# A change to a kernel

A Trainium2 kernel in raw Bass. Each change is traced through the code before it is run; then its result is given, and at the end why.

## The inputs

From the reference program:

~~~python
D_MODEL = 1024
BATCH = 1
SEQ = 256
DEPTH = 1
N_MIXERS = 2
ATT_HEADS = 8
ATT_HEAD_DIM = D_MODEL // ATT_HEADS
MOBA_BLOCK = 256
MOBA_TOPK = 3
MOBA_QUERY_CHUNK = 32
MLSTM_HEADS = 8
MLSTM_DV = D_MODEL // MLSTM_HEADS
MLSTM_DQK = MLSTM_DV // 2
MLSTM_CHUNK = 64
GATE_SOFTCAP = 15.0
D_FF = 4 * D_MODEL
RMS_EPS = 1e-6
N_ATTN_LAYERS = (DEPTH + N_MIXERS - 1) // N_MIXERS
N_MLSTM_LAYERS = DEPTH // N_MIXERS
DEPTH_2 = 2
CHUNK = 64
Q_BLOCK = 128
HEAD_DIM = 64
CONV_WIDTH = D_MODEL // 2
LRU_WIDTH = D_MODEL // 2
CONV_GROUPS = CONV_WIDTH // HEAD_DIM
LRU_HEADS = LRU_WIDTH // HEAD_DIM
SHORT_CONV_K = 3
LRU_CONV_K = 4
RG_C = 8.0
SB_HEADS = D_MODEL // HEAD_DIM
D_FF_2 = ((8 * D_MODEL // 3 + 255) // 256) * 256
N_MOD = 6
EPS = 1e-6
_drawn_inputs = setup_inputs
def setup_inputs(seed=0):
    out = dict(first_inputs(seed))
    for name, value in second_inputs(seed + 1).items():
        if name != "x":
            out[name + "_2"] = value
    return out
def setup_inputs(seed=0):
    import zlib
    import numpy as np
    out = dict(_drawn_inputs(seed))
    spreads = {}
    factors = {'l0_ada_b_2': 2.716,
     'l0_mix_norm_2': 8.0,
     'l0_conv_b_b_2': 64.0,
     'l0_rg_a_w_2': 3.487,
     'l0_rg_a_b_2': 64.0,
     'l0_rg_x_b_2': 64.0,
     'l0_ffn_norm_2': 64.0,
     'l1_ada_b_2': 4.141,
     'l1_mix_norm_2': 64.0,
     'l1_q_norm_2': 64.0,
     'l1_k_norm_2': 64.0,
     'l1_ffn_norm_2': 64.0,
     'l1_w_qkv_2': 2.669,
     'l1_w_out_2': 2.672}
    for name, (base, spread) in spreads.items():
        noise = np.random.default_rng([zlib.crc32(name.encode()), seed]).standard_normal(out[name].shape)
        drawn = base * np.exp(spread * noise) if base else spread * noise
        out[name] = __import__('jax').numpy.asarray(drawn.astype(out[name].dtype))
    for name, factor in factors.items():
        out[name] = (out[name] * factor).astype(out[name].dtype)
    return out
~~~

## The kernel

This version passes the check below. Parts that the changes do not touch are left out, as marked.

~~~python
from contextlib import ExitStack
import concourse.bass as bass
from concourse import mybir
F32 = mybir.dt.float32
F32R = mybir.dt.float32r
ALU = mybir.AluOpType
ACT = mybir.ActivationFunctionType
AX = mybir.AxisListType
P = 128
TOK = 256
NT = TOK // P
D = 1024
KB = D // P
CH = 512
HALF = 256
UNIT = 2048
# ... lines 17 to 33 left out
U_QKV1 = 0
U_WO1 = U_QKV1 + 12
U_MLP = U_WO1 + 4
U_WIN = U_MLP + 4 * NJ_MLP
U_WOUT0 = U_WIN + 10
U_SG0 = U_WOUT0 + 4
U_QKV2 = U_SG0 + 3 * NJ_SG
U_WOUT1 = U_QKV2 + 12
U_SG1 = U_WOUT1 + 4
U_END = U_SG1 + 3 * NJ_SG
R_CONV_A, R_CONV_B, R_CONV_BIAS, R_RG_A, R_RG_X, R_LAMBDA, N_ROWS = 0, 3, 7, 8, 9, 10, 11
def steps(text):
    return [(s[0], int(s[1:])) for s in text.split()]
ATT_STEPS = steps("""L1 U0 H2 L2 U1 H3 E0 L3 U2 H4 T0 L4 U3 H5 L5 E1 X0 G0 G1 U4 H6 L6 Y0 U5 H7 E2 S0 L7 G2 G3 G4 U6 H8 A0 S1 L8
    U7 H9 E3 L9 W0 A1 S2 U8 H10 W1 G5 L10 A2 S3 G6 U9 H11 E4 W2 L11 A3 S4 G7 U10 H12 W3 G8 L12 A4 S5 G9
    U11 E5 A5 W4 S6 V0 V1 V2 V3 S7 W5 H13 L13 A6 A7 G10 G11 U12 W6 W7 V4 V5 V6 V7 H14 L14 G12 U13 H15 J30 G13 J31 G14
    G15 U14 H16 L16 U15""")
STICK_STEPS = steps("""H4 L4 H5 L5 Q0 R0 N0 H6 L6 H7 L7 P4 H8 L8 P5 T0 B0 H9 L9 P6 H10 L10 P7 Q1 R1 N1 H11 L11 P8 H12 L12
    P9 T1 B1 H13 L13 P10 H14 L14 P11 Q2 R2 N2 H15 L15 P12 H16 L16 P13 T2 B2 H17 L17 P14 H18 L18 P15 Q3 R3 N3 H19
# ... lines 53 to 59 stand in the diff
ADA_ORDER = tuple(range(12)), (0, 1, 2, 3, 4, 5, 8, 9, 6, 7, 10, 11)
QKV_CHUNKS = (0, 2, 1, 3, 4, 5)
WIN_CHUNKS = (4, 3, 1, 2, 0)
OUT_LO_FIRST = ((0, 0), (1, 0), (0, 1), (1, 1))
OUT_HI_FIRST = ((0, 1), (1, 1), (0, 0), (1, 0))
def plus(base, i, per):
    return base if i is None else i * per + base
def block_program(nc, a, out):
    ctx = ExitStack()
    with ctx:
        def sb(name, shape, dt=F32):
            return ctx.enter_context(nc.sbuf_tensor(name, shape, dt))
        def ps(name, shape):
            return ctx.enter_context(nc.psum_tensor(name, shape, F32))
        def sem(name):
            return ctx.enter_context(nc.semaphore(name))
        w_raw = sb("w_raw", [P, SLOTS, PART])
        w_hi = sb("w_hi", [P, SLOTS, PART], F32R)
        w_lo = sb("w_lo", [P, SLOTS, PART], F32R)
# ... lines 79 to 84 left out
        aT_hi, aT_lo = aT[:, 0, :, :], aT[:, 1, :, :]
        hT_hi = sb("hT_hi", [P, 4, TOK], F32R)
# ... lines 87 to 98 left out
        sums = sb("sums", [P, 2])
# ... lines 100 to 118 left out
        SH_M, G_M, GATE_M, SH_F, G_F, GATE_F = (mod[:, c * D:(c + 1) * D] for c in range(6))
# ... lines 120 to 156 left out
        last_h = aT_hi[:, 0:4, :], aT_lo[:, 0:4, :]
# ... lines 158 to 163 left out
        def out_pairs(n):
# ... lines 165 to 167 left out
            return ub[:, n - 2, :].rearrange("p (b n) -> p b n", n=TOK), aT_hi[:, b, :], aT_lo[:, b, :]
        def sum_bank(m):
            if m in (18, 19):
                return acc[:, 2 + m % 2, :]
            if m < 8:
                return (tp[:, 1, :] if m < 4 else acc[:, 1, :], ub[:, 0, :], ub[:, 1, :], acc[:, 2, :])[m % 4]
            return (tp if m < 12 else ub)[:, m % 2, :]
        def flat(h):
            return h.rearrange("p b n -> p (b n)")
        apart = {2 * u + 1: tuple(flat(part) for part in pair) for u, pair in (
            (U_WO1 + 2, (hT_hi[:, :, :], hT_lo[:, :, :])),
            (U_WIN - 2, (aT_hi[:, 4:KB, :], aT_lo[:, 4:KB, :])),
            (U_WOUT0 + 2, (aT_hi[:, 4:KB, :], aT_lo[:, 4:KB, :])),
            (U_QKV2 - 1, (aT_hi[:, 4:KB, :], aT_lo[:, 4:KB, :])),
            (U_WOUT1 + 2, (aT_hi[:, 0:4, :], aT_lo[:, 0:4, :])))}
        before_in_slot = {v + SLOTS: v - SLOTS for v in apart}
        before_in_slot.update({2 * U_QKV2 + 1: 2 * U_QKV2 - 5, 2 * U_QKV2 + 3: 2 * U_QKV2 - 3})
        def slot_of(v):
            return (v + 2 * (v % 2) * (v > 2 * U_QKV2)) % SLOTS
        def rounded_part(v):
            return apart[v][0] if v in apart else w_hi[:, slot_of(v), :]
# ... lines 189 to 194 stand in the diff
            return banks.rearrange("p a (b n) -> p a b n", n=TOK)
        def blocks_of(banks):
            return banks.rearrange("p a (b n) -> p b a n", n=TOK)
        NORMS_T = 3, 5
        def norm_banks(k, t):
            if k in NORMS_T:
                return [acc[:, 2 * t, :], acc[:, 2 * t + 1, :]]
            if k == 1:
                return [acc[:, 0, :], acc[:, 1, :]]
            if k == 2:
                return [tp[:, 0, :], tp[:, 1, :]]
            return [ub[:, 0, :], ub[:, 1, :]] if t else [tp[:, 0, :], tp[:, 1, :]]
        x_loaded = [sem("x_loaded0"), sem("x_loaded1")]
        rows_loaded = sem("rows_loaded")
        small_loaded = sem("small_loaded")
        gain_spread = sem("gain_spread")
        gain_loaded = [sem(f"gain_loaded{n}") for n in range(8)]
        w_loaded = [sem(f"w_loaded{n}") for n in range(SLOTS)]
        hi_done = sem("hi_done")
        lo_done = sem("lo_done")
        w_used = sem("w_used")
# ... lines 216 to 223 left out
        ada_used = sem("ada_used")
        ada_sum = sem("ada_sum")
        ada_out = sem("ada_out")
        ada_hi = sem("ada_hi")
        ada_lo = sem("ada_lo")
# ... lines 229 to 328 left out
        def parts_to(u, i=None, per=0):
            return plus(2 * u, i, 2 * per)
# ... lines 331 to 334 left out
        def _(sp):
# ... lines 336 to 361 left out
            def load_ada(slot, rb, cols_of, before=None, i=None, per=0):
                if before is not None:
                    sp.wait_ge(ada_used, plus(before, i, per))
# ... lines 365 to 476 left out
            project_out(U_WOUT1, w_out1, OUT_LO_FIRST)
# ... lines 478 to 485 left out
        def _(pool):
# ... lines 487 to 497 left out
            def row_rstd(tiles=(0, 1)):
                for t in tiles:
                    n_rstd[0] += 1
                    pool.wait_ge(sq_done, n_rstd[0])
                    chained(pool.tensor_scalar(var[:, t:t + 1], sums[:, t:t + 1], 1.0 / D, EPS, ALU.mult, ALU.add))
# ... lines 503 to 525 left out
            for lo, n, q0 in ((0, P, 0), (P, TOK, P)):
                part = neg_dist[:, lo:lo + n]
                pool.affine_select(out=part, in_=part, compare_op=ALU.is_ge, fill=NEG, base=q0,
                                   pattern=[[-1, n]], channel_multiplier=1).then_inc(consts, 1)
            for step, n in ATT_STEPS:
                if step == "E" and n < 3:
                    start_sums(0, n)
            pool.wait_ge(o_ready, HEADS)
            pool.wait_ge(mix_used, 11)
            start_sums(1, 0, mod_next)
            half_var(0, 0)
            half_var(1, 0)
            half_var(0, 0)
            half_var(1, 0)
            half_var(0, 0)
            half_var(0, 0)
            half_var(1, 1)
            half_var(1, 0)
            row_rstd()
# ... lines 545 to 550 stand in the diff
            for last in (P - 1, SC - 1, SC + P - 1):
                pool.memset(stick_new[:, last:last + 1], 1.0).then_inc(new_sticks, 1)
            row_rstd()
            for q in range(2):
                c = slice(q * HALF, (q + 1) * HALF)
                pool.wait_ge(last_gated, q + 1)
                pool.tensor_tensor(x[:, 1, c], x[:, 1, c], xn[:, 1, c], ALU.add).then_inc(last_added, 1)
        @block.scalar
        def _(act):
            n_chain = [0]
            def chained(ins):
                n_chain[0] += 1
                ins.then_inc(act_chain, 1)
                act.wait_ge(act_chain, n_chain[0])
            def split_hi(u, i=None, per=0):
                if u >= U_END:
                    return
                for v in range(2 * u, 2 * u + 2):
                    split_part(v, i, per)
# ... lines 570 to 580 left out
            def row_square(t, src):
                n_sq[0] += 1
                act.activation(squares[:, t, :], src, ACT.Square, accum_out=sums[:, t:t + 1]).then_inc(sq_done, 1)
# ... lines 584 to 609 left out
            def norm_hi(k, t):
                for g in range(2):
                    act.wait_ge(nT_done, 4 * k + 2 * t + g + 1)
                    act.activation(aT_hi[:, 4 * g:4 * g + 4, t * P:(t + 1) * P],
                                   norm_banks(k, t)[g].rearrange("p (b n) -> p b n", n=P), ACT.Copy).then_inc(n_hi, 1)
            def ada_parts(layer, n0, n1):
                for n in range(n0, n1):
# ... lines 617 to 621 left out
                    act.activation(dst, sum_bank(12 * layer + n), ACT.Copy).then_inc(ada_out, 1)
            def copy_chunk(u, bank, ct):
                act.wait_ge(w_used, parts_to(u + 2))
# ... lines 625 to 627 left out
            def copy_features(u, bank, dst, b):
                act.wait_ge(w_used, parts_to(u + 2))
# ... lines 630 to 634 left out
            def copy_v(u, n):
                act.wait_ge(w_used, parts_to(u + 2))
                act.activation(vtok[:, 0, n * CH:(n + 1) * CH], acc[:, 2 * n, :], ACT.Copy).then_inc(v_a, 1)
            act.dma_start(gain[0:1, 0, :], gains[0].rearrange("(a n) -> a n", a=1)).then_inc(gain_loaded[0], 16)
            def first_norm(u):
# ... lines 640 to 642 left out
                for t in range(NT):
# ... lines 644 to 646 left out
                    chained(act.activation(log_var[:, t:t + 1], sums[:, t:t + 1], ACT.Ln, scale=1.0 / D, bias=eps[:, 0:1]))
# ... lines 648 to 652 left out
            def rounded(dst, src):
                act.activation(dst[0], src, ACT.Copy).then_inc(ada_hi, 1)
            for step, n in ATT_STEPS:
# ... lines 656 to 683 left out
                elif step == "V":
                    act.wait_ge(o_ready, n + 1)
                    act.activation(aT_hi[:, n, :], o_bank[n][:, 0:TOK], ACT.Copy).then_inc(o_hi, 1)
            def mlp_norm(u):
# ... lines 688 to 693 left out
                act.wait_ge(w_used, parts_to(u - 1))
# ... lines 695 to 714 left out
            def mlp_first(u):
                ada_parts(0, 2, 4)
                split_hi(u + 2)
                act.wait_ge(w_used, parts_to(u + 2))
# ... lines 719 to 723 left out
            def mlp_slice(u, j, i=None):
                split_hi(u + 2, i, 8)
                act.wait_ge(w_used, parts_to(u + 1, i, 8))
# ... lines 727 to 729 left out
                act.wait_ge(w_used, parts_to(u + 2, i, 8))
# ... lines 731 to 744 left out
                act.wait_ge(w_used, parts_to(u + 4, i, 8))
# ... lines 746 to 754 left out
            def win_norm(u):
# ... lines 756 to 766 left out
                act.wait_ge(w_used, parts_to(u))
# ... lines 768 to 783 left out
            for step, n in LRU_STEPS:
                if step == "H":
                    split_hi(U_WIN + n)
                elif step == "B":
                    if n == 6:
                        act.wait_ge(ada_used, 22)
# ... lines 790 to 793 left out
                elif step == "X":
                    if n == 0:
                        act.wait_ge(ada_used, 22)
                    else:
                        act.wait_ge(ada_sum, 10)
                    rounded(hT_sums, (G_F, GATE_F)[n])
                elif step == "W":
                    ada_parts(0, 10, 12)
                elif step == "E" and n == 1:
                    act.wait_ge(w_used, parts_to(U_WIN + 4))
# ... lines 804 to 809 left out
                elif step == "E":
                    act.wait_ge(w_used, parts_to(U_WIN + 2 * n + 2))
# ... lines 812 to 847 left out
                elif step == "Z" and n == 0:
                    act.wait_ge(lru_ya, 1)
                    act.activation(aT_hi[:, 0:LB, :], conv_a, ACT.Copy).then_inc(y_hi, 1)
            norm(U_SG0, 1, (0, 0, 2, 4))
            def swiglu(layer):
# ... lines 853 to 856 left out
                def first():
                    split_hi(u + 2)
                    act.wait_ge(w_used, parts_to(u + 2))
# ... lines 860 to 864 left out
                def one(v, j, i=None):
# ... lines 866 to 868 left out
                    act.wait_ge(w_used, parts_to(v + 1, i, 6))
                    act.wait_ge(act_h, plus(j0 + j, i, 2))
                    act.activation(sg_gate, ub[:, :, TOK:], ACT.Copy).then_inc(g_rest, 1)
                    split_part(2 * v + 5, i, 6)
                    act.wait_ge(g_sum, plus(g0 + j, i, 2))
                    act.wait_ge(h_ready, plus(j0 + j, i, 2))
                    act.activation(sg_silu, sg_gate, ACT.Silu).then_inc(act_h, 1)
                    split_part(2 * v + 6, i, 6)
                    act.wait_ge(w_used, parts_to(v + 2, i, 6))
                    act.activation(sg_up, tp[:, :, TOK:], ACT.Copy).then_inc(u_rest, 1)
                    split_part(2 * v + 7, i, 6)
                    hi(j, i)
                    if i is None and j == NJ_SG - 1:
                        return
                    split_part(2 * v + 8, i, 6)
                first()
                one(u + 2, 1)
                with act.Fori(0, (NJ_SG - 3) // 2) as i:
                    for q in range(2):
                        one(u + 5 + 3 * q, 2 + q, i)
# ... lines 889 to 894 stand in the diff
            for step, n in STICK_STEPS:
                if step == "H":
                    split_part(2 * U_QKV2 + n)
                elif step == "Q":
                    act.wait_ge(w_used, parts_to(U_QKV2 + 2 * n + 2))
                    if n >= 1:
                        act.wait_ge(qk_ss_done, n)
                    act.activation(qk_sq, acc[:, 2 * (n % 2):2 * (n % 2) + 2, :].rearrange("p t (h d) -> p (t h) d", d=SB_DH),
                                   ACT.Square).then_inc(qk_sq_done, 1)
                elif step == "N":
                    act.wait_ge(qk_ss_done, n + 1)
                    chained(act.activation(qk_rstd[:, :], qk_ss[:, :], ACT.Ln, scale=1.0 / SB_DH, bias=eps[:, 0:1]))
                    act.activation(qk_rstd[:, :], qk_rstd[:, :], ACT.Exp, scale=-0.5).then_inc(qk_rstd_done, 1)
                    if n == 3:
                        act.preload_act_table_set("sigmoid_and_others")
                elif step == "E":
                    copy_v(U_QKV2 + 2 * n, n - 4)
                elif step == "B":
                    copy_T(qkT, T0["qkv2"] + n, 4 * QKV_CHUNKS[n], qk_gain[:, n % 2:n % 2 + 1])
                elif step == "G":
                    act.wait_ge(z_masked, n + 1)
                    if n >= 1:
                        act.wait_ge(z_left, n)
                    z = ub[:, :, 0:SC]
                    act.activation(stick_keep.rearrange("p (h n) -> p h n", h=2), z, ACT.Sigmoid,
                                   scale=-SB_DH ** -0.5).then_inc(z_keep, 1)
                    if n >= 2:
                        act.wait_ge(wT_ready, n - 1)
                    act.activation(stick_w[:, n % 2, :].rearrange("p (h n) -> p h n", h=2), z, ACT.Sigmoid,
                                   scale=SB_DH ** -0.5).then_inc(z_beta, 1)
                elif step == "C":
                    act.wait_ge(wT_ready, n + 1)
                    act.activation(stick_wT[:, 2 * n:2 * n + 2, :], tp[:, :, 0:SC], ACT.Copy).then_inc(wT_copied, 1)
                elif step == "O":
# ... lines 929 to 934 stand in the diff
        def _(dve):
            n_chain = [0]
            def chained(ins):
                n_chain[0] += 1
                ins.then_inc(dve_chain, 1)
                dve.wait_ge(dve_chain, n_chain[0])
            def split_lo(u, i=None, per=0):
                if u >= U_END:
                    return
                for v in range(2 * u, 2 * u + 2):
                    split_part(v, i, per)
            def split_part(v, i=None, per=0):
                dve.wait_ge(hi_done, hi_count(v, i, per))
                dve.tensor_tensor(rest_part(v), w_raw[:, v % SLOTS, :], rounded_part(v).bitcast(F32),
                                  ALU.subtract).then_inc(lo_done, 1)
            def splits(u0, u1):
                for u in range(u0, u1):
                    split_lo(u)
            def bank_lo(dst, hi, bank):
                return dve.tensor_tensor(dst, bank, hi.bitcast(F32), ALU.subtract)
# ... lines 955 to 957 left out
            def norm_rows(t, g, shift, out=0):
# ... lines 959 to 961 left out
                for g in range(2):
                    if out:
                        dve.wait_ge(ada_out, out + g + 1)
# ... lines 965 to 967 left out
            def norm_lo(t, q):
                k = n_norm[0]
                n_norm[0] += t * q
                dve.wait_ge(n_hi, 4 * k + 2 * t + q + 1)
                part = (slice(None), slice(4 * q, 4 * q + 4), slice(t * P, (t + 1) * P))
                bank_lo(aT_lo[part], aT_hi[part], norm_banks(k, t)[q].rearrange("p (b n) -> p b n", n=P)).then_inc(n_lo, 1)
# ... lines 974 to 983 left out
            def mlp_norm(u, g_post, g):
# ... lines 985 to 995 left out
                dve.wait_ge(w_used, parts_to(u))
# ... lines 997 to 1004 left out
                norm_lo(0, 0)
                norm_lo(0, 1)
# ... lines 1007 to 1010 left out
                norm_lo(1, 0)
                norm_lo(1, 1)
            def win_norm(u, g_post, g, shift):
# ... lines 1014 to 1034 left out
                norm_lo(0, 0)
                residual(1)
                norm_lo(0, 1)
# ... lines 1038 to 1040 left out
                norm_lo(1, 0)
                norm_lo(1, 1)
# ... lines 1043 to 1045 left out
            def gate(t, g, n=None):
                part = columns(n)
                chained(dve.tensor_tensor(xn[:, t, part], acc_tile(t)[:, part], g[:, part], ALU.mult))
            def add_gated(t, n=None):
                part = columns(n)
                return dve.tensor_tensor(x[:, t, part], x[:, t, part], xn[:, t, part], ALU.add)
            def gated(t, g, n=None):
# ... lines 1053 to 1061 left out
            def gated_out(n, u_end, g_mod):
                dve.wait_ge(w_used, parts_to(u_end - 1))
                chained(gated(1, g_mod, 1))
                dve.wait_ge(half_done, n)
                gated(0, g_mod, 0).then_inc(x_ready, 1)
                dve.wait_ge(tile0_done, n + 1)
                gated(0, g_mod, 1).then_inc(x_ready, 1)
# ... lines 1069 to 1074 left out
                dve.wait_ge(w_used, parts_to(u_end))
                chained(gated_quarter(3, g_mod))
                added_quarter(3).then_inc(x_ready, 1)
            def gated_norm(n, u_end, g_mod, g, shift):
                dve.wait_ge(half_done, n)
                gated(0, g_mod, 0)
                dve.wait_ge(tile0_done, n + 1)
                gated(0, g_mod, 1).then_inc(x_ready, 1)
# ... lines 1083 to 1087 left out
                dve.wait_ge(w_used, parts_to(u_end))
# ... lines 1089 to 1093 left out
                norm_lo(0, 0)
                norm_lo(0, 1)
                norm_rows(1, g, shift)
                split_part(2 * u_end + 2)
                norm_lo(1, 0)
                norm_lo(1, 1)
                split_part(2 * u_end + 3)
            def gated_norm_halves(n, u_end, g_mod, g, shift, out):
                split_part(2 * u_end)
                dve.wait_ge(tile0_first, n // 2 + 1)
                gated(0, g_mod, 0)
                if out:
                    split_part(2 * u_end + 1)
                dve.wait_ge(tile0_done, n + 1)
                gated(0, g_mod, 1).then_inc(x_ready, 1)
                dve.wait_ge(x_ready, 2 * n + 1)
                norm_scale(0, g)
                dve.wait_ge(w_used, parts_to(u_end - 1))
                gated(1, g_mod, 0)
                norm_rows(0, g, shift, out)
                if not out:
# ... lines 1115 to 1124 stand in the diff
                split_part(2 * u_end + 3)
                norm_lo(1, 1)
            def ada(slot, loads, third, col, before, i=None, per=0, step=0, src=None, dst=None):
                dve.wait_ge(ada_loaded[slot], plus(16 * loads, i, 16 * step))
                if before:
                    dve.wait_ge(ada_used, plus(before, i, per))
                part = mod[:, third * UNIT:(third + 1) * UNIT] if dst is None else dst
                dve.scalar_tensor_tensor(part, ada_slot[slot] if src is None else src, silu_c[:, bass.ds(col, 1)], part,
                                         ALU.mult, ALU.add).then_inc(ada_used, 1)
            def ada_mix(n):
                if n == 0:
                    dve.wait_ge(cols_done, 2)
                    dve.wait_ge(ada_bias, 16 * 3)
                dve.wait_ge(mix_loaded[n % 6], 16 * (n // 6 + 1))
                if n >= 2:
                    dve.wait_ge(mix_used, n - 1)
                part = mod[:, n % 2 * D:(n % 2 + 1) * D]
                dve.scalar_tensor_tensor(part, mix_slot[n % 6], silu_c[:, n // 2:n // 2 + 1], part,
                                         ALU.mult, ALU.add).then_inc(mix_used, 1)
            n_rests = [0]
            def rounded_rest(dst, src):
                n_rests[0] += 1
                dve.wait_ge(ada_hi, n_rests[0])
                dve.tensor_tensor(dst[1], src, dst[0].bitcast(F32), ALU.subtract).then_inc(ada_lo, 1)
            def ada_gain(layer, c, out):
                dve.wait_ge(ada_out, out)
                g = 4 + 2 * layer + (c == 4)
                dve.wait_ge(gain_loaded[g], 16)
                part = mod[:, c * D:(c + 1) * D]
                dve.scalar_tensor_tensor(part, part, 1.0, gain[:, g % 4, :], ALU.add, ALU.mult).then_inc(ada_gain_done, 1)
            def copy_chunk(u, bank, ct):
                dve.wait_ge(w_used, parts_to(u + 2))
# ... lines 1157 to 1159 left out
            def copy_features(u, bank, dst, b):
                dve.wait_ge(w_used, parts_to(u + 2))
# ... lines 1162 to 1166 left out
            def copy_v(u, n):
                dve.wait_ge(w_used, parts_to(u + 2))
                dve.tensor_copy(vtok[:, 1, n * CH:(n + 1) * CH], acc[:, 2 * n + 1, :]).then_inc(v_v, 1)
            for t in range(NT):
# ... lines 1171 to 1178 left out
                norm_lo(t, 0)
                norm_lo(t, 1)
# ... lines 1181 to 1213 left out
            for step, n in ATT_STEPS:
# ... lines 1215 to 1236 left out
                elif step == "V":
                    dve.wait_ge(o_hi, n + 1)
                    bank_lo(aT_lo[:, n, :], aT_hi[:, n, :], o_bank[n][:, 0:TOK]).then_inc(o_lo, 1)
# ... lines 1240 to 1258 left out
            def mlp_sum(j, h, i=None):
                part = gbuf[:, 2 * h:2 * h + 2, :]
                dve.wait_ge(m_rest, plus(2 * j + h - 1, i, 4))
                dve.tensor_tensor(part, part, (ub, tp)[h][:, :, 0:TOK], ALU.add).then_inc(m_sum, 1)
# ... lines 1263 to 1323 left out
            for step, n in LRU_STEPS:
# ... lines 1325 to 1334 left out
                elif step == "X":
                    rounded_rest(hT_sums, (G_F, GATE_F)[n])
                elif step == "F":
                    for m in (8, 9):
                        dve.wait_ge(ada_sum, m + 1)
                        dve.tensor_copy(mod[:, m * CH:(m + 1) * CH], sum_bank(m)).then_inc(ada_out, 1)
                elif step == "I":
                    dve.wait_ge(ada_out, 10)
# ... lines 1343 to 1355 left out
                elif step == "K":
# ... lines 1357 to 1372 left out
                elif step == "R":
                    dve.wait_ge(lru_yb, 1)
                    dve.wait_ge(y_hi, 1)
                    dve.tensor_tensor(hT_lo[:, :, :], lru_h, hT_hi[:, :, :].bitcast(F32),
                                      ALU.subtract).then_inc(y_lo, 1)
# ... lines 1378 to 1381 left out
                elif step == "Z":
                    dve.wait_ge(y_hi, 2)
                    dve.tensor_tensor(aT_lo[:, 0:LB, :], conv_a, aT_hi[:, 0:LB, :].bitcast(F32),
                                      ALU.subtract).then_inc(y_lo, 1)
            dve.wait_ge(ada_gain_done, 2)
            gated_norm_halves(2, U_SG0, GATE_M, G_F, SH_F, 0)
            def swiglu(layer):
# ... lines 1389 to 1414 left out
                    split_part(2 * v + 6, i, 6)
                    dve.wait_ge(u_rest, plus(g0 + j, i, 2))
                    dve.tensor_tensor(sg_up, sg_up, tp[:, :, 0:TOK], ALU.add).then_inc(u_sum, 1)
                    dve.wait_ge(u_sum, plus(g0 + j, i, 2))
                    dve.wait_ge(act_h, plus(j0 + j + 1, i, 2))
                    dve.tensor_tensor(sg_h, sg_silu, sg_up, ALU.mult).then_inc(h_ready, 1)
                    split_part(2 * v + 7, i, 6)
                    hidden_lo(j, i)
                    if i is None and j == NJ_SG - 1:
                        return
                    split_part(2 * v + 8, i, 6)
                first()
                one(u + 2, 1)
                if layer == 0:
                    ada_gain(1, 1, 16)
                    dve.wait_ge(ada_bias, 96)
                with dve.Fori(0, (NJ_SG - 3) // 2) as i:
                    for q in range(2):
                        one(u + 5 + 3 * q, 2 + q, i, kb=q if layer == 0 else None)
                one(u + 3 * NJ_SG - 4, NJ_SG - 1)
                split_lo(u + 3 * NJ_SG)
            swiglu(0)
            dve.wait_ge(ada_gain_done, 3)
            gated_norm(3, U_QKV2, gate_ffn, G_M, SH_M)
            ada_gain(1, 4, 20)
            dve.wait_ge(small_loaded, 16 * 8)
            def qk_norm(c):
                src = acc[:, 2 * (c % 2):2 * (c % 2) + 2, :].rearrange("p t (h d) -> p (t h) d", d=SB_DH)
                dst = tokbuf[:, (T0["qkv2"] + c) % 2, :, :].rearrange("p t (h d) -> p (t h) d", d=SB_DH)
                dve.wait_ge(qk_rstd_done, c + 1)
                if c >= 2:
                    dve.wait_ge(cT1, T0["qkv2"] + c - 1)
                dve.tensor_tensor(dst, src, qk_rstd[:, :].unsqueeze(2).broadcast_to([P, 16, SB_DH]),
                                  ALU.mult).then_inc(chunk_v, 1)
            def stick_mask(p):
                dve.wait_ge(z_ready, p + 1)
                diag = ub[:, :, :].rearrange("p a (b n) -> p (a b) n", n=TOK)[:, :, 0:P]
                dve.tensor_tensor(diag, diag, sb_mask[:, :].unsqueeze(1).broadcast_to([P, 4, P]), ALU.add).then_inc(z_masked, 1)
            def stick_left_of(p):
                n = 2 * SC - 1
                if p >= 1:
                    dve.wait_ge(z_w, p)
                dve.wait_ge(z_keep, p + 1)
# ... lines 1458 to 1466 left out
            for step, n in STICK_STEPS:
                if step == "L":
                    split_part(2 * U_QKV2 + n)
                elif step == "R":
                    dve.wait_ge(qk_sq_done, n + 1)
                    dve.reduce_sum(qk_ss[:, :], qk_sq, AX.X).then_inc(qk_ss_done, 1)
                elif step == "E":
                    copy_v(U_QKV2 + 2 * n, n - 4)
                elif step == "N":
                    qk_norm(n)
                elif step == "B":
                    copy_T(qkT, T0["qkv2"] + n, 4 * QKV_CHUNKS[n], qk_gain[:, n % 2:n % 2 + 1])
                elif step == "M":
                    stick_mask(n)
                elif step == "A":
                    stick_left_of(n)
                elif step == "D":
                    stick_weights(n)
                elif step == "O":
# ... lines 1486 to 1491 stand in the diff
            dve.wait_ge(ada_out, 24)
            gated_out(5, U_END, gate_ffn)
        @block.tensor
        def _(pe):
            def part_ready(v, i=None, per=0):
                pe.wait_ge(lo_done, plus(v + 1, i, 2 * per))
            def project_tile(v, t, k, outp, op_hi, op_lo, start, stop):
                wh, wl, q = rounded_part(v), rest_part(v), slice(t * P, (t + 1) * P)
                for n in range(2):
                    c = slice(n * CH, (n + 1) * CH)
                    pe.matmul(outp, op_hi[:, k + n, q], wh[:, c], start=start and n == 0, stop=False)
                    pe.matmul(outp, op_hi[:, k + n, q], wl[:, c], start=False, stop=False)
                    last = pe.matmul(outp, op_lo[:, k + n, q], wh[:, c], start=False, stop=stop and n == 1)
                return last
            def project(u, h, bank, i=None, per=0, first=0, operand=None, lo_count=0, parts=(0, 1)):
                op_hi, op_lo = operand or (aT_hi[:, 4 * h:4 * h + 4, :], aT_lo[:, 4 * h:4 * h + 4, :])
                if lo_count:
                    for q in range(2):
# ... lines 1510 to 1615 left out
            def project_T(u, h, banks, i=None, per=0):
                for q in range(2):
                    v = 2 * u + q
                    part_ready(v, i, per)
                    for f in range(2):
                        outp = banks[f][:, h * TOK:(h + 1) * TOK]
                        for k in range(4):
                            c, b = slice(k * HALF + f * P, k * HALF + (f + 1) * P), 4 * q + k
                            wh, wl = rounded_part(v)[:, c], rest_part(v)[:, c]
                            pe.matmul(outp, wh, aT_hi[:, b, :], start=b == 0, stop=False)
                            pe.matmul(outp, wh, aT_lo[:, b, :], start=False, stop=False)
                            last = pe.matmul(outp, wl, aT_hi[:, b, :], start=False, stop=b == KB - 1)
                    last.then_inc(w_used, 1)
            def project_T_wide(u, banks, i=None, per=0):
                for q in range(2):
                    v = 2 * u + q
                    part_ready(v, i, per)
                    for f in range(2):
                        for k in range(4):
                            c, b = slice(k * HALF + f * P, k * HALF + (f + 1) * P), 4 * q + k
                            pe.matmul(banks[f], rounded_part(v)[:, c], aT[:, :, b, :], start=b == 0, stop=False)
                            last = pe.matmul(banks[f][:, 0:TOK], rest_part(v)[:, c], aT_hi[:, b, :], start=False,
                                             stop=b == KB - 1)
                    last.then_inc(w_used, 1)
            def entry(u, banks, behind_T0, before_T1, gated=False, ada_parts=0, tile1_out=0):
                k = n_norm[0]
                n_norm[0] += 1
                def products(t, p, op, w, begin=False, end=False):
                    v, blocks = 2 * u + p, 4 if gated else 2
                    part = w(v)
                    for n in range(blocks):
                        b = 4 * (p % 2) + n if gated else 2 * p + n
                        out = banks[t][:, HALF * (p // 2):HALF * (p // 2 + 1)] if gated else banks[t]
                        width = HALF if gated else CH
                        last = pe.matmul(out, op[:, b, t * P:(t + 1) * P], part[:, n * width:(n + 1) * width],
                                         start=begin and n == 0, stop=end and n == blocks - 1)
                    return last
                def half(t, p):
                    pe.wait_ge(n_hi, 4 * k + 2 * t + 1 + (p % 2 if gated else p // 2))
                norm_T(k, 0)
                behind_T0()
                for t in range(NT):
                    hi, lo = rounded_part, rest_part
                    order = ((0, hi), (0, lo), (1, hi), (1, lo), (2, hi), (3, hi)) if gated else (
                        (0, hi), (1, hi), (0, lo), (1, lo), (2, hi), (3, hi))
                    if t == 1 and tile1_out:
                        pe.wait_ge(ada_out, tile1_out)
                    for p, w in order:
# ... lines 1664 to 1668 left out
                        products(t, p, aT_hi, w, p == 0 and w is hi)
                    if t == 0:
                        for p in range(4):
                            if p == 2:
                                if ada_parts:
                                    pe.wait_ge(ada_out, ada_parts)
                                before_T1()
                                norm_T(k, 1)
                            pe.wait_ge(n_lo, 4 * k + 1 + (p % 2 if gated else p // 2))
                            products(0, p, aT_lo, rounded_part)
                    elif not gated:
                        pe.wait_ge(n_lo, 4 * k + 3)
                        for p in range(2):
                            products(1, p, aT_lo, rounded_part).then_inc(w_used, 1)
                    else:
                        for p in range(2):
                            pe.wait_ge(n_lo, 4 * k + 3 + p)
                            products(1, p, aT_lo, rounded_part).then_inc(w_used, 1)
                pe.wait_ge(n_lo, 4 * k + 4)
                for p in range(2, 4):
                    part_ready(2 * u + p)
                    products(0, p, aT_hi, rest_part, end=p == 3)
                    products(1, p, aT_hi, rest_part)
                    products(1, p, aT_lo, rounded_part, end=p == 3).then_inc(w_used, 1)
# ... lines 1693 to 1705 left out
            def out_last(u, order, lo_count=0, sums=()):
                v, h = 2 * u + 4, order[2][1]
                op_hi, op_lo = aT_hi[:, 4 * h:4 * h + 4, :], aT_lo[:, 4 * h:4 * h + 4, :]
# ... lines 1709 to 1736 left out
                if sums:
                    ada_sums(1, *sums)
# ... lines 1739 to 1757 left out
            entry(U_QKV1, (acc[:, 0, :], acc[:, 1, :]), no_sums, no_sums)
# ... lines 1759 to 1770 left out
            for step, n in ATT_STEPS:
# ... lines 1772 to 1800 left out
                    pe.wait_ge(cT_v, C0["qkv1"] + (4 if n >= HEADS // 2 else 2))
                    if n >= 2:
                        pe.wait_ge(s_max, n - 1)
                    scores(n, qkT[:, n, :], qkT[:, HEADS + n, :]).then_inc(s_ready, 1)
                elif step == "W":
                    pe.wait_ge(s_norm, 2 * n + 2)
                    pe.wait_ge(cT_a, C0["qkv1"] + chunks)
                    pe.wait_ge(cT_v, C0["qkv1"] + chunks)
                    if n >= 2:
                        pe.wait_ge(pT_copied, n - 1)
                    weights_T(n, prob[:, n % 4, :]).then_inc(pT_ready, 1)
                    weights = n + 1
                elif step == "V":
                    pe.wait_ge(v_a, 2)
                    pe.wait_ge(v_v, 2)
                    pe.wait_ge(pT_copied, HEADS if n >= 6 else n + 1)
                    if n >= 4:
                        pe.wait_ge(s_max, HEADS)
                    f = slice(n * DH, (n + 1) * DH)
# ... lines 1820 to 1836 stand in the diff
                    if m >= 8 and m not in (18, 19):
                        pe.wait_ge(ada_out, m - 1)
                    of = mod_next if layer and c < 4 else mod
                    pe.matmul(sum_bank(m), ones[:, :], of[:, c * CH:(c + 1) * CH], start=True,
                              stop=True).then_inc(ada_sum, 1)
            pe.wait_ge(consts, 2)
            pe.wait_ge(mix_used, 16)
            ada_sums(0, 0, 2)
            entry(U_MLP, tp_banks, lambda: ada_sums(0, 2, 3), lambda: ada_sums(0, 3, 4), tile1_out=1)
            pe.wait_ge(ada_out, 4)
            def mlp_slice(j, i=None):
                u = U_MLP + 4 * j - 2
                if j > 1:
                    pe.wait_ge(m_sum, plus(2 * j - 3, i, 4))
                project_T_wide(u, ub_banks, i, 8)
                if j > 1:
                    pe.wait_ge(m_sum, plus(2 * j - 2, i, 4))
                else:
                    pe.wait_ge(h_ready, 1)
                    hidden_T(htok, acc)
                project_T_wide(u + 1, tp_banks, i, 8)
# ... lines 1858 to 1869 left out
            pe.wait_ge(ada_used, 22)
            pe.wait_ge(post_scaled, 3)
            ada_sums(0, 4, 6)
            entry(U_WIN, (acc[:, 0, :], acc[:, 1, :]), lambda: ada_sums(0, 6, 7), lambda: ada_sums(0, 7, 8), tile1_out=5)
            for step, n in LRU_STEPS:
                if step == "U" and 1 < n < 10:
                    c = n // 2
                    if n == 2:
                        pe.wait_ge(ada_out, 8)
# ... lines 1879 to 1891 left out
                    if n < 12:
                        out_unit(U_WOUT0, OUT_HI_FIRST, n - 10, (hT_hi, hT_lo), lo_count=1 - n % 2)
                    elif n == 12:
                        out_last(U_WOUT0, OUT_HI_FIRST, 2)
                elif step == "S":
                    if n == 1:
                        pe.wait_ge(ada_out, 10)
                    rounded_sums(8 + 2 * n, hT_halves(), n + 1)
                elif step == "T":
                    pe.wait_ge(chunk_a, T0["win"] + 1)
                    pe.wait_ge(chunk_v, T0["win"] + 1)
                    chunk_T(T0["win"], C0["win"])
                elif step == "G":
                    pe.wait_ge(small_loaded, 16 * 8)
                    pe.wait_ge(lru_xr, 1)
                    if n == 1:
                        pe.wait_ge(lru_r, 1)
                    for b in range(LB):
                        last = pe.matmul(ub[:, b // 2, (b % 2) * TOK:(b % 2 + 1) * TOK], rg_w[:, n, b, :],
# ... lines 1911 to 1923 stand in the diff
                    if j > 1:
                        pe.wait_ge(g_sum, plus(g0 + j - 1, i, 2))
                    project_T_wide(v, ub_banks, i, 6)
                    if j > 1:
                        pe.wait_ge(u_sum, plus(g0 + j - 1, i, 2))
                    else:
                        pe.wait_ge(h_ready, j0 + 1)
                        hidden_T(sg_h, acc)
                    project_T_wide(v + 1, tp_banks, i, 6)
                    pe.wait_ge(hT_lo_done, plus(j0 + j, i, 2))
                    down(v + 2, (j - 1) % 2, i, 6, first=j == 1, left=last_left if i is None and j == NJ_SG - 1 else (),
                         close=close)
                one(1)
                with pe.Fori(0, (NJ_SG - 3) // 2) as i:
                    for q in range(2):
                        one(2 + q, i)
                one(NJ_SG - 1, close=layer == 1)
                if layer:
                    pe.wait_ge(g_sum, g0 + NJ_SG - 1)
# ... lines 1943 to 1950 stand in the diff
            def third_sum():
                pe.wait_ge(tile1_gated, 1)
                ada_sums(1, 6, 7)
            entry(U_QKV2, (acc[:, 0, :], acc[:, 1, :]), third_sum, last_sum, ada_parts=18)
            def pair_scores(p):
                for q, k, lo in ((slice(0, P), slice(0, P), 0), (slice(P, TOK), slice(0, TOK), P)):
                    for e in range(2):
                        f = slice(SB_DH * e, SB_DH * (e + 1))
                        last = pe.matmul(ub[:, e, lo:lo + k.stop], qkT[f, p, q], qkT[f, KB + p, k], start=True, stop=True)
                return last
            def pair_weighted(p):
                out = pair_out(p)
                for v, q, w in ((0, slice(0, TOK), slice(0, TOK)), (1, slice(P, TOK), slice(TOK, SC))):
                    for e in range(2):
                        f = slice(SB_DH * e, SB_DH * (e + 1))
                        last = pe.matmul(out[f, q], vtok[:, v, p * P + SB_DH * e:p * P + SB_DH * (e + 1)],
                                         stick_wT[:, 2 * p + e, w], start=v == 0, stop=v == 1)
                return last
            for step, n in STICK_STEPS:
                if step == "P" and n < 24:
                    c = n // 4
                    if n == 4:
                        pe.wait_ge(ada_out, 20)
# ... lines 1974 to 1977 left out
                elif step == "P":
# ... lines 1979 to 1983 left out
                    if n < 28:
                        out_unit(U_WOUT1, OUT_LO_FIRST, n // 2 - 12, (hT_hi, hT_lo), parts=(n % 2,))
                    elif n == 28:
                        out_last(U_WOUT1, OUT_LO_FIRST, sums=(8, 10))
# ... lines 1988 to 2034 left out
~~~

## The check

Each version is built for the chip and then run in the instruction-level simulator with its race detector on. The run must end, and the outputs must be finite and agree with the reference within bounds. A version can fail by a data race, a semaphore race, a deadlock, NaN or inf, wrong values, a read of memory that it has not written, or a refusal by the build. The simulator fills memory that was never written with NaN and refuses most reads of bytes that still belong to an earlier tile.

## Change 1, to the kernel above

~~~diff
--- before.py
+++ after.py
@@ -53,7 +53,7 @@
     P16 S0 M0 L19 G0 H20 A0 P17 T3 S1 M1 H21 D0 L20 G1 A1 P18 W0 S2 M2 D1 B3 H22 C0 G2 L21 A2
     P19 W1 S3 M3 D2 H23 C1 G3 L22 A3 P20 W2 S4 M4 D3 H24 C2 E4 G4 L23 A4 P21 W3 S5 V0 V1 M5 D4 H25 C3 G5 L24 A5 O0
     P22 W4 S6 V2 V3 M6 D5 H26 C4 G6 L25 A6 O1 P23 W5 S7 E5 M7 D6 H27 C5 G7 L26 A7 D7 P24 W6 H28 L27 C6
-    P25 W7 L28 V4 V5 C7 O2 H29 L29 P26 V6 V7 O3 H30 L30 P27 H31 L31 P28 H32 P29 H33 P30""")
+    P25 W7 L28 V4 V5 C7 O2 H29 L29 P26 V6 V7 O3 H30 L30 P27 H31 L31 P28 K0 H32 P29 H33 P30""")
 LRU_STEPS = steps("""B6 U0 H2 L2 U1 H3 E0 L3 M6 U2 H4 T0 L4 C0 B7 U3 H5 E1 L5 U4 H6 G0 L6 M7 X0 U5 H7 S0 F0 X1 G1 D0 E2
     L7 U6 S1 H8 L8 D1 U7 H9 L9 Q0 E3 P0 U8 H10 W1 Y0 L10 R0 J0 U9 H11 E4 L11 K0 U10 H12 Z0 L12 Z1
     U11 H13 L13 I0 U12 H14 U13""")
@@ -189,6 +189,7 @@
         def rest_part(v):
             return apart[v][1] if v in apart else w_lo[:, slot_of(v), :]
         hT_sums = flat(hT_hi[:, :, :]), flat(hT_lo[:, :, :])
+        aT_sums = flat(aT_hi[:, 0:4, :]), flat(aT_lo[:, 0:4, :])
         def ada_of(j, t):
             return 3 * (j % 2) + t
         def blocks_in(banks):
@@ -545,6 +546,8 @@
             pool.wait_ge(xn_done, 16)
             start_sums(1, 1)
             start_sums(1, 2)
+            pool.wait_ge(ada_hi, 3)
+            pool.tensor_tensor(aT_sums[1], GATE_M, aT_sums[0].bitcast(F32), ALU.subtract).then_inc(ada_lo, 1)
             row_rstd()
             pool.wait_ge(ada_gain_done, 3)
             chained(pool.memset(stick_new, 0.0))
@@ -889,6 +892,8 @@
                 one(u + 3 * NJ_SG - 4, NJ_SG - 1)
                 split_hi(u + 3 * NJ_SG)
             swiglu(0)
+            act.wait_ge(ada_used, 40)
+            rounded(aT_sums, GATE_M)
             norm(U_QKV2, 1, (4, 4, 6, 8))
             act.wait_ge(small_loaded, 16 * 8)
             act.preload_act_table_set("natural_log_exp_and_others")
@@ -929,6 +934,10 @@
                     act.wait_ge(so_ready, 2 * n + 2)
                     bank, hi, _ = out_pairs(n)
                     act.activation(hi, bank, ACT.Copy).then_inc(so_hi, 1)
+                elif step == "K":
+                    act.wait_ge(ada_used, 40)
+                    act.wait_ge(w_used, parts_to(U_WOUT1 + 2))
+                    rounded(hT_sums, GATE_F)
             norm(U_SG1, 1, (8, 8, 10, 12))
             swiglu(1)
         @block.vector
@@ -1115,10 +1124,10 @@
                     split_part(2 * u_end + 1)
                 dve.wait_ge(w_used, parts_to(u_end))
                 gated(1, g_mod, 1).then_inc(x_ready, 1)
+                norm_lo(0, 0)
+                norm_lo(0, 1)
                 dve.wait_ge(x_ready, 2 * n + 2)
                 norm_scale(1, g)
-                norm_lo(0, 0)
-                norm_lo(0, 1)
                 norm_rows(1, g, shift)
                 split_part(2 * u_end + 2)
                 norm_lo(1, 0)
@@ -1486,6 +1495,8 @@
                     dve.wait_ge(so_hi, n + 1)
                     bank, hi, lo = out_pairs(n)
                     bank_lo(lo, hi, bank).then_inc(so_lo, 1)
+                elif step == "K":
+                    rounded_rest(hT_sums, GATE_F)
             dve.wait_ge(ada_gain_done, 4)
             gated_norm_halves(4, U_SG1, GATE_M, G_F, SH_F, 20)
             swiglu(1)
@@ -1820,17 +1831,17 @@
                     weighted(o_bank[n][:, 0:TOK], probT[:, n, :], vtok[:, 0, f], vtok[:, 1, f]).then_inc(o_ready, 1)
             ub_banks = ub[:, 0, :], ub[:, 1, :]
             tp_banks = tp[:, 0, :], tp[:, 1, :]
-            def rounded_sums(m, halves, n):
+            def rounded_sums(m, halves, n, of=(0, 1)):
                 pe.wait_ge(ada_lo, n)
-                for i in range(2):
+                for i in of:
                     hi, lo = (part[i] for part in halves)
                     out = sum_bank(m + i) if len(hi.shape) == 2 else blocks_of_bank(sum_bank(m + i), hi.shape[-1])
                     pe.matmul(out, ones_r[:, :], hi, start=True, stop=False)
                     pe.matmul(out, ones_r[:, :], lo, start=False, stop=True).then_inc(ada_sum, 1)
             def blocks_of_bank(bank, n):
                 return bank.rearrange("p (b n) -> p b n", n=n)
-            def hT_halves():
-                return [[part[:, i * CH:(i + 1) * CH] for i in range(2)] for part in hT_sums]
+            def hT_halves(sums=hT_sums):
+                return [[part[:, i * CH:(i + 1) * CH] for i in range(2)] for part in sums]
             def ada_sums(layer, n0, n1):
                 for n in range(n0, n1):
                     c, m = ADA_ORDER[layer][n], 12 * layer + n
@@ -1911,13 +1922,18 @@
                                          xr[:, b, :], start=True, stop=True)
                     last.then_inc(lru_gate, 1)
             pe.wait_ge(ada_used, 24)
+            def gate_sum(h):
+                pe.wait_ge(ada_out, 21 + h)
+                rounded_sums(22, hT_halves(), 4, (h,))
             def swiglu(layer):
                 u, j0, g0 = SG_U[layer], H0[layer], S0[layer]
                 last_left = () if layer else (2 * ((NJ_SG - 2) % 2) + 1,)
-                m = 8 * layer
                 if not layer:
                     ada_sums(1, 0, 2)
-                entry(u, tp_banks, lambda: ada_sums(1, m + 2, m + 3), lambda: ada_sums(1, m + 3, m + 4), gated=True)
+                if layer:
+                    entry(u, tp_banks, lambda: gate_sum(0), lambda: gate_sum(1), gated=True)
+                else:
+                    entry(u, tp_banks, lambda: ada_sums(1, 2, 3), lambda: ada_sums(1, 3, 4), gated=True)
                 pe.wait_ge(ada_out, (16, 24)[layer])
                 def one(j, i=None, close=False):
                     v = u + 3 * j - 1
@@ -1943,8 +1959,8 @@
                 pe.wait_ge(hT_hi_done, j0 + NJ_SG)
                 down(u + 3 * NJ_SG - 1, (NJ_SG - 1) % 2, lo_count=j0 + NJ_SG, final=True, left=last_left, quarters=layer == 1)
             swiglu(0)
-            pe.wait_ge(ada_used, 40)
-            ada_sums(1, 4, 6)
+            pe.wait_ge(ada_out, 16)
+            rounded_sums(16, hT_halves(aT_sums), 3)
             def last_sum():
                 pe.wait_ge(x_ready, 8)
                 ada_sums(1, 7, 8)
~~~

### Trace

1. Hunks, in diff order.
- `K0` enters STICK_STEPS between `P28` and `H32`.
- `aT_sums` names blocks 0:4 of aT_hi and aT_lo, flattened to [128, 1024].
- Pool waits `ada_hi` 3, writes `aT_sums[1]` from GATE_M, and increments `ada_lo`.
- ACT, after swiglu(0), waits `ada_used` 40, writes `aT_sums[0]`, and increments `ada_hi`.
- ACT `K` waits `ada_used` 40 and `w_used` for U_WOUT1+2, writes hT_hi from GATE_F, and increments `ada_hi`.
- DVE moves two `norm_lo(0, ...)` calls ahead of the x_ready wait and `norm_scale(1, g)`.
- DVE `K` calls `rounded_rest(hT_sums, GATE_F)`: writes hT_lo, increments `ada_lo`.
- PE: `rounded_sums` gains `of`, and `hT_halves` takes an argument.
- PE: `gate_sum(h)` replaces layer 1's sums 22 and 23. `rounded_sums(16, ..., 3)` replaces `ada_sums(1, 4, 6)`.

2. Column and bank indices. Old `ada_sums(1, 4, 6)` had c = 4, 5, which is mod[:, 2048:3072] = GATE_M, with m = 16, 17. `sum_bank(16)` and `sum_bank(17)` are ub[:, 0] and ub[:, 1]. The new call uses 16+0 and 16+1 over the two 512-column halves, so it is the same. Old n = 10, 11 had c = 10, 11 (GATE_F) and m = 22, 23. `gate_sum` uses 22+h with half h, again the same banks. The waits were `ada_out` m-1 = 21, 22, and `21 + h` equals them. For 16 and 17 the old waits were 15 and 16; the new single wait is 16. The `ada_sum` increments stay one per half. Closed.

3. Is aT_hi free when ACT writes GATE_M into it? In ACT's last `one`, v = u + 3*NJ_SG - 4, and `act.wait_ge(w_used, parts_to(v + 2, i, 6))` covers units v and v+1, the last two `project_T_wide` calls that read aT. The later `down` takes its hidden operands from hT, and its weight part kept in aT lies in blocks 4:KB. The ACT write therefore follows all projections. Pool's aT_lo write follows `ada_hi` 3, so it also follows them. Closed by that w_used wait.

4. Is ub free for `rounded_sums(16)`? ACT reads ub into sg_gate and then waits `g_sum`, which covers the DVE side. Then come `ada_hi` 3, Pool, `ada_lo` 3 and PE. Both readers are ordered before the matmul. Closed.

5. Could the norm of U_QKV2 overwrite aT before the sums are read? `norm_hi` waits nT_done, incremented by PE transposes issued in `entry(U_QKV2, ...)` after `rounded_sums(16, ...)`. The Trainium skill's TensorE page says matmuls start and complete in program order, so the sums have read aT. `norm_lo` waits n_hi behind that. Closed.

6. Pool's operands: GATE_M and the bitcast aT_hi are both SBUF, and the output is SBUF F32R. Pool touches no PSUM. GATE_M was complete at `ada_used` 40, which ACT waited before raising `ada_hi` to 3. The copy back into GATE_M comes after `ada_sum`, behind PE's `ada_lo` 3. Does Pool's wait before `row_rstd()` block anything? ACT's third `rounded` precedes `norm(U_QKV2, ...)`, so it does not wait for that rstd. The body of `start_sums` is left out. No printed line makes a cycle.

7. The DVE reordering in `gated_norm_halves`. `norm_lo(0, 0)` waits `n_hi` 4k+1, needing the PE transposes of tile 0 and ACT's copy. `norm_rows(0, ...)` and `gated(1, g_mod, 1).then_inc(x_ready, 1)` both come earlier. ACT may want x_ready for tile 1's squares, and that increment is already issued. aT_lo is free through `dve.wait_ge(w_used, parts_to(u_end))`. On PE, `norm_T(k, 0)` precedes `behind_T0()`, so gate_sum(0) does not delay tile 0's transposes. Closed.

8. Counts of `ada_hi`. ACT calls `rounded` at LRU X0 (1), LRU X1 (2), after swiglu(0) (3), and at STICK K0 (4). Pool's `wait_ge(ada_hi, 3)` matches the third.

9. Counts on DVE. `n_rests` starts at 0 and rises only in `rounded_rest`. X0: n_rests = 1, waits `ada_hi` 1. X1: n_rests = 2, waits 2. The third rest is made by Pool in a bare `tensor_tensor`, which does not touch the counter. K0: n_rests = 3, so DVE runs `dve.wait_ge(ada_hi, 3)`. The hT_hi it needs is announced by `ada_hi` 4. Is value 3 old by then? PE passed `ada_lo` 3 before `entry(U_QKV2)`, so `ada_hi` 3 was reached before the STICK steps.

10. Does another wait order DVE's K0 behind ACT's K0? DVE's previous step is L31, whose wait is `hi_done` for part 2*U_QKV2 + 31. ACT's H31 supplies it, and H31 comes before K0 in ACT's list. ACT then waits `w_used` parts_to(U_WOUT1 + 2) and writes hT_hi. H32 comes after K0, but DVE has no L32 before K0. The O3 pair is earlier as well. So nothing orders DVE's read of `dst[0].bitcast(F32)` with ACT's write of the same hT_hi bytes.

11. What about DVE's write to hT_lo? PE's P24 to P27 read `(hT_hi, hT_lo)` through `out_unit(U_WOUT1, ...)`. Only ACT waits for those w_used counts at K0. DVE inherits the same `w_used` count through L31, which waits for the `hi_done` of ACT's H31, and H31 waits for that count. Thus hT_lo is not overwritten while PE still reads it. This is no second unordered pair.

12. `ada_lo` increments: X0 and X1 give 1 and 2, Pool 3, DVE K0 4. Pool's precedes DVE's through PE's wait for 3 and the norm chain. PE's wait for 4 in `gate_sum` therefore has a single source, and the semaphore itself is not ambiguous. The early K0 also ends, so there is no deadlock.

13. Weighing. Indices, banks, the Pool stage and the reordered norm close. The K0 rest waits one count too low on every schedule, leaving ACT's hT_hi write against DVE's read unordered. Wrong gate sums could follow, but the race detector meets the unordered accesses first. The forecast is a data race on hT_hi at step K0.

Verdict before the run: it fails with a data race (chance of passing: 4 in 100).

### Result

The version failed with a data race.

~~~text
RaceCondition: Single-core race (core 0)
READ(hT_hi) without proper synchronization with prior op WRITE(hT_hi) which is Activation instruction #508, but this READ is only synchronized with Activation instructions through #507.
Prior Instruction I-2116 : ACT Activation wait:S[w_used]>=218 out=[dt.float32r@hT_hi_set:[[1024, 128], [1, 1024]]] in=[dt.float32@mod_set+5120:[[6144, 128], [1, 1024]], 0, 1, 0] func=ActivationFunctionType.Copy  update:S[ada_hi]++1
Current Instruction I-3550 : DVE TensorTensor wait:S[ada_hi]>=3 out=[dt.float32r@hT_lo_set:[[1024, 128], [1, 1024]]] in=[dt.float32@mod_set+5120:[[6144, 128], [1, 1024]], dt.float32@hT_hi_set:[[1024, 128], [1, 1024]]] op=AluOpType.subtract  update:S[ada_lo]++1
~~~

## Trying a fix

Steps 9 and 10 of the trace found this fault. The message's I-2116 is ACT's K0 copy into hT_hi, Activation #508; I-3550 is DVE's K0 subtract, held only by `ada_hi` 3 and so synchronized through #507. Pool's third rest never advances `n_rests`, so DVE must count it.

~~~diff
--- before.py
+++ after.py
@@ -1497,4 +1497,5 @@
                     bank_lo(lo, hi, bank).then_inc(so_lo, 1)
                 elif step == "K":
+                    n_rests[0] += 1
                     rounded_rest(hT_sums, GATE_F)
             dve.wait_ge(ada_gain_done, 4)
~~~

The counter goes from 2 to 4 at K0, so DVE waits for ACT's fourth `ada_hi`. That orders its hT_hi read; its hT_lo write was already behind P24 to P27. No deadlock is seen: H24 to H27 and L24 to L27 already supply the parts those products need. `ada_lo` still reaches 4. The remaining risk is a fault in layer 1's norm, the moved `norm_lo` calls or left-out lines that the first race hid. Chance of passing: 86 in 100.

The patched version passed the check.

The run confirms that counting Pool's rest lets the check pass; the patched version was not run on a chip. It cures the fault and gives up no part of the change and no overlap that was safe. K0 is the last printed `rounded_rest` call, so no other place needs mending. The first cause says "held only by `ada_hi` 3 and so synchronized through #507". The "so" is wrong: `ada_hi` 3 is reached before the stick steps; #507 is likely H31's split, which L31 awaits through `hi_done`.

## Why change 1 failed

The rule that decides the case is in the message (a read must be synchronized with the prior write) and in the Trainium skill's overview: engines run in parallel and synchronize only through semaphores. Before the change both `rounded` calls, X0 and X1, had their rests on DVE, so the helper's call count equalled ACT's count; GATE_F was summed directly and hT was not rewritten at this point. By that rule a chip would be exposed too: DVE could subtract old hT_hi bytes and leave a wrong low part of GATE_F. Not run.

The trace in hindsight. The forecast was right. Steps 8 and 9 decided it, and step 10 ruled out another order; the message bears them out. Step 11's pair, PE reading hT_lo and DVE writing it, is ordered and unreported. That rests on left-out lines, the body of `out_unit` and the waits in ACT's `split_part`. The patched version orders DVE's write behind ACT's `w_used` wait as well. Steps 4 and 6 also lean on left-out lines, the `g_sum` increment and `start_sums`. The patched version keeps the bank mapping, the Pool stage and the moved `norm_lo` calls, so the simulator accepts them together; the chip is not settled by that.

To carry over. When a step that uses up one increment of a shared semaphore is written without the helper that counts the waits, on the same engine or another, recount the threshold of every later call of that helper against all increments. A count one too low can already be met and then does not order the wait behind the increment it was meant for.
